# A change to a kernel

A Trainium2 kernel in raw Bass. Each change is traced through the code before it is run; then its result is given, and at the end why.

## The inputs

From the reference program:

~~~python
D_MODEL = 1024
BATCH = 1
SEQ = 1024
DEPTH = 1
DEC_BATCH = 1
DEC_SEQ = 64
PAST_LEN = 1024
CHUNK = 64
N_META = 16
HEAD_DIM = 64
A_HEADS = D_MODEL // HEAD_DIM
A_KV_HEADS = A_HEADS // 8
WINDOW = 128
WIN_CHUNKS = WINDOW // CHUNK
B_HEADS = D_MODEL // HEAD_DIM
B_KV_HEADS = 1
IDX_HEADS = 8
IDX_DIM = 64
TOPK_MAX = 256
Q_BLOCK = 128
INDEX_SCALE = (IDX_HEADS * IDX_DIM) ** -0.5
D_FF = 4 * D_MODEL
META_SLOTS = 2 * A_KV_HEADS + 2 * B_KV_HEADS
SPLIT_SIZES = (A_HEADS * HEAD_DIM, A_KV_HEADS * HEAD_DIM, A_KV_HEADS * HEAD_DIM,
               B_HEADS * HEAD_DIM, B_KV_HEADS * HEAD_DIM, B_KV_HEADS * HEAD_DIM,
               IDX_HEADS * IDX_DIM, IDX_DIM, IDX_HEADS, D_MODEL, D_MODEL)
D_IN = (A_HEADS + 2 * A_KV_HEADS + B_HEADS + 2 * B_KV_HEADS) * HEAD_DIM + IDX_HEADS * IDX_DIM + IDX_DIM + IDX_HEADS + 2 * D_MODEL
EPS = 1e-6
kernel_name = "hybrid_swa_sink_dsa_stream_step"
_drawn_inputs = setup_inputs
def setup_inputs(seed: int = 0) -> dict:
    key = jax.random.key(seed)
    ks = jax.random.split(key, 20)
    f32 = jnp.float32
    win = min(WINDOW, PAST_LEN)
    nrm = lambda k, shape, sc=1.0: jax.random.normal(k, shape, f32) * sc
    gain = lambda k: 1.0 + 0.05 * jax.random.normal(k, (DEPTH, D_MODEL), f32)
    return {
        "x_prompt": nrm(ks[0], (BATCH, SEQ, D_MODEL)),
        "x_sample": nrm(ks[1], (DEC_BATCH, DEC_SEQ, D_MODEL)),
        "cache_k_a": nrm(ks[2], (DEPTH, DEC_BATCH, win, A_KV_HEADS, HEAD_DIM)),
        "cache_v_a": nrm(ks[3], (DEPTH, DEC_BATCH, win, A_KV_HEADS, HEAD_DIM)),
        "cache_k_b": nrm(ks[4], (DEPTH, DEC_BATCH, PAST_LEN, B_KV_HEADS, HEAD_DIM)),
        "cache_v_b": nrm(ks[5], (DEPTH, DEC_BATCH, PAST_LEN, B_KV_HEADS, HEAD_DIM)),
        "cache_ki_b": nrm(ks[6], (DEPTH, DEC_BATCH, PAST_LEN, IDX_DIM)),
        "cache_meta": nrm(ks[7], (DEPTH, DEC_BATCH, N_META, META_SLOTS, HEAD_DIM)),
        "meta_tokens": nrm(ks[8], (N_META, D_MODEL)),
        "g_pre_mix": gain(ks[9]),
        "w_in": nrm(ks[10], (DEPTH, D_MODEL, D_IN), D_MODEL ** -0.5),
        "attn_sinks": nrm(ks[11], (DEPTH, A_HEADS), 0.5),
        "w_o": nrm(ks[12], (DEPTH, D_MODEL, D_MODEL), D_MODEL ** -0.5),
        "g_post_mix": gain(ks[13]),
        "g_pre_mlp": gain(ks[14]),
        "w_up": nrm(ks[15], (DEPTH, D_MODEL, D_FF), D_MODEL ** -0.5),
        "w_down": nrm(ks[16], (DEPTH, D_FF, D_MODEL), D_FF ** -0.5),
        "g_post_mlp": gain(ks[17]),
    }
def setup_inputs(seed=0):
    import zlib
    import numpy as np
    out = dict(_drawn_inputs(seed))
    spreads = {}
    factors = {'attn_sinks': 6.13}
    for name, (base, spread) in spreads.items():
        noise = np.random.default_rng([zlib.crc32(name.encode()), seed]).standard_normal(out[name].shape)
        drawn = base * np.exp(spread * noise) if base else spread * noise
        out[name] = __import__('jax').numpy.asarray(drawn.astype(out[name].dtype))
    for name, factor in factors.items():
        out[name] = (out[name] * factor).astype(out[name].dtype)
    return out
~~~

## The kernel

This version passes the check below. Parts that the changes do not touch are left out, as marked.

~~~python
from contextlib import ExitStack
import concourse.bass as bass
from concourse import mybir
F32 = mybir.dt.float32
F32R = mybir.dt.float32r
ALU = mybir.AluOpType
ACT = mybir.ActivationFunctionType
P = 128
D = 1024
KT = D // P
HD = 64
HEADS = 16
CHUNK = 64
N_PROMPT, N_SAMPLE, N_META = 1024, 64, 16
N_QUERY = N_PROMPT + N_SAMPLE
N_TOK = N_QUERY + N_META
TILES = 9
# ... lines 18 to 20 left out
IDX_HEADS = 8
# ... lines 22 to 24 left out
INDEX_SCALE = (IDX_HEADS * HD) ** -0.5
# ... lines 26 to 30 left out
FAR = 1e30
TAKEN = -3.4e38
UNSEEN = -3.0e38
def slope(h):
    return 2.0 ** (-8.0 * (h + 1) / HEADS)
def tile_rows(t):
    return P if t < SAMPLE_TILE else N_SAMPLE
def tile_tokens(t):
    return P if t < SAMPLE_TILE else N_SAMPLE + N_META
# ... lines 40 to 46 left out
def refine_rstd(dve, step, n, out, rstd, mean_sq, work):
    dve.tensor_scalar(work, rstd, rstd, mean_sq, ALU.mult, ALU.mult).then_inc(step, 1)
    dve.wait_ge(step, n + 1)
    dve.tensor_scalar(work, work, -0.5, 1.5, ALU.mult, ALU.add).then_inc(step, 1)
    dve.wait_ge(step, n + 2)
    dve.tensor_tensor(out, rstd, work, ALU.mult).then_inc(step, 1)
    dve.wait_ge(step, n + 3)
def input_norm(nc, top, c, xT, ps, x_prompt, x_sample, meta_tokens, g_pre_mix):
    xT_hi, xT_lo = xT
    with ExitStack() as ctx:
        sb = lambda n, s, d=F32: ctx.enter_context(nc.sbuf_tensor(n, s, d))
        sem = lambda n: top.enter_context(nc.semaphore(n))
# ... lines 59 to 79 left out
        with nc.Block() as block:
            @block.sync
            def _(sp):
                sp.dma_start(gain[:], g_pre_mix[0:1, :].to_broadcast([P, D])).then_inc(gains_loaded, 16)
                for t in range(TILES):
# ... lines 85 to 89 left out
                    else:
                        sp.dma_start(dst[0:N_SAMPLE], x_sample[0]).then_inc(x_loaded[t % 2], 16)
                        sp.dma_start(dst[N_SAMPLE:N_SAMPLE + N_META], meta_tokens).then_inc(x_loaded[t % 2], 16)
# ... lines 93 to 126 left out
            def _(dve):
# ... lines 128 to 137 left out
                for t in range(TILES):
# ... lines 139 to 141 left out
                    dve.tensor_scalar(mean_sq[:n, t:t + 1], sum_sq[:n, t:t + 1], 1.0 / D, EPS, ALU.mult, ALU.add).then_inc(rstd_ready, 1)
# ... lines 143 to 149 left out
                    dve.scalar_tensor_tensor(out=x_norm[:n, t % 2, :], in0=x_in[:n, t % 2, :], scalar=rstd[:n, t:t + 1],
                                             in1=gain[:n, :], op0=ALU.mult, op1=ALU.mult).then_inc(normed, 1)
                    if t >= 1:
                        split_lo(t - 1)
                split_lo(TILES - 1)
            @block.tensor
            def _(pe):
                pe.wait_ge(const_ready, 2)
                for t in range(TILES):
                    n = tile_tokens(t)
                    pe.wait_ge(normed, t + 1)
                    for g in range(2):
                        u = 2 * t + g
                        if u >= 4:
                            pe.wait_ge(lo_done, u - 3)
                        for k in range(4):
                            last = pe.transpose(ps[:, u % 4, k * P:k * P + n],
                                                x_norm[:n, t % 2, (4 * g + k) * P:(4 * g + k + 1) * P],
                                                c["ident"][:n, :n])
                        last.then_inc(transposed, 1)
TOKEN_MAJOR, GATE, FEATURE_MAJOR = "token-major", "gate", "feature-major"
CHUNKS = [(TOKEN_MAJOR, T_COLS)]
CHUNKS += [(FEATURE_MAJOR, [(QI, 512)])]
CHUNKS += [(FEATURE_MAJOR, [(QB + 512 * j, 512)]) for j in range(2)]
CHUNKS += [(FEATURE_MAJOR, [(QA + 512 * j, 512)]) for j in range(2)]
CHUNKS += [(GATE, [(GA + 512 * j, 512)]) for j in range(4)]
QT_ROW = {QA: 0, QA + 512: 512, QB: 1024, QB + 512: 1536, QI: 2048}
TOK_BLOCKS = [(0, 364), (364, 362), (726, 362)]
INDEX_TILES = [8, 7, 6, 5, 4, 3, 2]
INDEX_CHUNK = 2
def keys_seen(t):
    return P * (t + 1) if t < SAMPLE_TILE else PAST + N_SAMPLE
def groups_of(c):
    kind = CHUNKS[c][0]
    if kind == FEATURE_MAJOR:
        return [(f, t0, n) for f in range(4) for t0, n in TOK_BLOCKS]
    rows = tile_tokens if kind == TOKEN_MAJOR else tile_rows
    return [(None, t * P, rows(t)) for t in range(TILES)]
# ... lines 188 to 194 stand in the diff
        sem = lambda n: top.enter_context(nc.semaphore(n))
        w_raw = sb("w_raw", [P, RAW, 512])
        w_hi = sb("w_hi", [P, 2, KT, 512], F32R)
        w_lo = sb("w_lo", [P, 2, KT, 512], F32R)
        stage = sb("stage", [P, STAGE, 512])
        w_idx = sb("w_idx", [P, TILES, IDX_HEADS])
        kp = sb("kp", [P, 2, N_PROMPT], F32R)
        ks = sb("ks", [P, 2, N_QUERY], F32R)
        rel = sb("rel", [P, 2, N_QUERY])
# ... lines 204 to 213 stand in the diff
        group_done, group_out = sem("p2_group_done"), sem("p2_group_out")
        wi_copied = sem("p2_wi_copied")
        stored = [sem(f"p2_stored{i}") for i in range(STAGE)]
        k_loaded, k_turned, k_hi_done, k_lo_done = (sem(f"p2_k_{n}") for n in ("loaded", "turned", "hi_done", "lo_done"))
        q_loaded, q_hi_done, q_lo_done = sem("p2_q_loaded"), sem("p2_q_hi_done"), sem("p2_q_lo_done")
        idx_done, rel_done, weighted, added = sem("p2_idx_done"), sem("p2_rel_done"), sem("p2_weighted"), sem("p2_added")
# ... lines 220 to 231 stand in the diff
        with nc.Block() as block:
            @block.sync
            def _(sp):
                def store(ch, g):
                    kind, segs = CHUNKS[ch]
                    f, t0, n = groups_of(ch)[g]
                    u = GROUP_BASE[ch] + g
                    sp.wait_ge(group_out, u + 1)
                    src = stage[:, u % STAGE, :]
                    if kind == TOKEN_MAJOR:
                        sp.dma_start(t_scr[t0:t0 + n, :], src[:n, 0:T_WIDTH]).then_inc(stored[u % STAGE], 16)
                    elif kind == GATE:
                        col = segs[0][0] - GA
                        sp.dma_start(gate_scr[t0:t0 + n, col:col + 512], src[:n, :]).then_inc(stored[u % STAGE], 16)
                    else:
                        row = QT_ROW[segs[0][0]] + f * P
                        sp.dma_start(q_scr[row:row + P, t0:t0 + n], src[:, 0:n]).then_inc(stored[u % STAGE], 16)
                def all_stored(ch):
                    for u in range(GROUP_BASE[ch + 1] - STAGE, GROUP_BASE[ch + 1]):
                        sp.wait_ge(stored[u % STAGE], stores(u))
                def load_q(i):
                    t = INDEX_TILES[i]
                    r = tile_rows(t)
                    src = q_scr[2048:2560, t * P:t * P + r].rearrange("(h d) n -> d h n", d=HD)
                    for half in range(2):
                        sp.dma_start(q_raw[half * HD:(half + 1) * HD, :, 0:r], src).then_inc(q_loaded, 16)
# ... lines 258 to 264 stand in the diff
                for ch in range(N_CH):
                    for g in range(len(groups_of(ch))):
                        store(ch, g)
                        if INDEX_CHUNK <= ch < INDEX_CHUNK + len(INDEX_TILES) - 1 and g == 3:
                            i = ch - INDEX_CHUNK + 1
                            sp.wait_ge(q_lo_done, i)
                            load_q(i)
                    if ch == 0:
                        all_stored(0)
                        for half in range(2):
                            sp.dma_start(k_raw[:, 0:8, half, :],
                                         t_scr[0:N_PROMPT, T_KI:T_KI + HD].rearrange("(j p) d -> p j d", p=P)).then_inc(k_loaded, 16)
                            sp.dma_start(k_raw[:, 8:16, half, :],
                                         cache_ki_b[0, 0].rearrange("(j p) d -> p j d", p=P)).then_inc(k_loaded, 16)
                            sp.dma_start(k_raw[0:N_SAMPLE, 16, half, :],
                                         t_scr[N_PROMPT:N_QUERY, T_KI:T_KI + HD]).then_inc(k_loaded, 16)
                    if ch == 1:
                        all_stored(1)
                        load_q(0)
# ... lines 284 to 291 stand in the diff
                    ch, k = divmod(n, KT)
                    if n >= RAW:
                        act.wait_ge(w_lo_done, n - RAW + 1)
                    col = 0
                    for c0, w in CHUNKS[ch][1]:
                        act.dma_start(w_raw[:, n % RAW, col:col + w], w_in[0, k * P:(k + 1) * P, c0:c0 + w])\
                           .then_inc(w_loaded[n % RAW], 16)
                        col += w
                def split_hi(n):
                    ch, k = divmod(n, KT)
                    w = unit_cols(ch)
                    act.wait_ge(w_loaded[n % RAW], w_loads(n))
                    if ch >= 2:
                        act.wait_ge(group_done, GROUP_BASE[ch - 1])
                    act.activation(w_hi[:, ch % 2, k, 0:w], w_raw[:, n % RAW, 0:w], ACT.Copy).then_inc(w_hi_done, 1)
                    if n + RAW - 1 < N_CH * KT and n >= 1:
                        load_unit(n + RAW - 1)
                def evacuate(ch, g):
                    kind, segs = CHUNKS[ch]
                    f, t0, n = groups_of(ch)[g]
                    u = GROUP_BASE[ch] + g
                    act.wait_ge(group_done, u + 1)
                    if u >= STAGE:
                        act.wait_ge(stored[u % STAGE], stores(u - STAGE))
                    dst = stage[:, u % STAGE, :]
                    bank = ps[:, u % BANKS, :]
                    if kind == TOKEN_MAJOR:
                        t = t0 // P
                        act.activation(w_idx[:n, t, :], bank[:n, T_WI:T_WI + IDX_HEADS], ACT.Copy, scale=INDEX_SCALE)\
                           .then_inc(wi_copied, 1)
                        act.activation(dst[:n, 0:T_WIDTH], bank[:n, 0:T_WIDTH], ACT.Copy).then_inc(group_out, 1)
                    elif kind == GATE:
                        act.activation(dst[:n, :], bank[:n, :], ACT.Sigmoid).then_inc(group_out, 1)
                    elif segs[0][0] == QI:
                        act.activation(dst[:, 0:n], bank[:, 0:n], ACT.Copy).then_inc(group_out, 1)
                    else:
                        pair = (QT_ROW[segs[0][0]] % D) // P + f
                        act.activation(dst[:, 0:n], bank[:, 0:n], ACT.Copy,
                                       scale=c["q_scale"][:, pair:pair + 1]).then_inc(group_out, 1)
                def keys_hi(j):
                    _, tiles, n, dst, col = K_GROUPS[j]
                    act.wait_ge(k_turned, j + 1)
                    act.activation(dst[:, 0, col:col + tiles * n], ps[:, 4, 0:tiles * n], ACT.Copy).then_inc(k_hi_done, 1)
                def queries_hi(i):
                    r = tile_rows(INDEX_TILES[i])
                    act.wait_ge(q_loaded, 32 * (i + 1))
                    if i >= 1:
                        act.wait_ge(idx_done, IDX_HEADS * i)
                    act.activation(q_st[:, :, 0:r], q_raw[:, :, 0:r], ACT.Copy).then_inc(q_hi_done, 1)
                def relu(i, h):
                    n, r = keys_seen(INDEX_TILES[i]), tile_rows(INDEX_TILES[i])
                    v = IDX_HEADS * i + h
                    act.wait_ge(idx_done, v + 1)
# ... lines 345 to 351 stand in the diff
                for n in range(RAW):
                    load_unit(n)
                for n in range(KT):
                    split_hi(n)
                for ch in range(N_CH):
                    i = ch - INDEX_CHUNK
                    if 0 <= i < len(INDEX_TILES):
                        queries_hi(i)
                    for g in range(len(groups_of(ch))):
                        evacuate(ch, g)
                        if g < KT and ch + 1 < N_CH:
# ... lines 363 to 370 stand in the diff
                    ch, k = divmod(n, KT)
# ... lines 372 to 379 stand in the diff
                def queries_lo(i):
                    r = tile_rows(INDEX_TILES[i])
                    pool.wait_ge(q_hi_done, i + 1)
                    pool.wait_ge(w_lo_done, KT * (i + INDEX_CHUNK + 1))
                    pool.wait_ge(added, IDX_HEADS * i)
                    pool.tensor_tensor(q_st[HD:, :, 0:r], q_raw[HD:, :, 0:r], q_st[HD:, :, 0:r].bitcast(F32),
                                       ALU.subtract).then_inc(q_lo_done, 1)
                def add_head(i, h):
                    t = INDEX_TILES[i]
                    n, r = keys_seen(t), tile_rows(t)
                    v = IDX_HEADS * i + h
# ... lines 391 to 400 stand in the diff
                        pool.tensor_tensor(out, out, rel[:r, v % 2, 0:n], ALU.add).then_inc(added, 1)
                pool.iota(dist[:], pattern=[[-1, N_PROMPT + P]], base=N_PROMPT, channel_multiplier=1,
                          allow_small_or_imprecise_dtypes=True).then_inc(dist_iota, 1)
                for n in range(KT):
                    split_lo(n)
                for ch in range(N_CH):
                    i = ch - INDEX_CHUNK
                    if 0 <= i < len(INDEX_TILES):
                        queries_lo(i)
# ... lines 410 to 429 stand in the diff
                                      dst[:, 0, col:col + tiles * n].bitcast(F32), ALU.subtract).then_inc(k_lo_done, 1)
# ... lines 431 to 440 stand in the diff
                        dve.max(top8[:r], work).then_inc(dve_step, 1)
                        dve.wait_ge(dve_step, steps + 1)
                        dve.match_replace(work, top8[:r], work, TAKEN).then_inc(dve_step, 1)
                        dve.wait_ge(dve_step, steps + 2)
                        steps += 2
# ... lines 446 to 454 stand in the diff
                    kind = CHUNKS[ch][0]
                    f, t0, n = groups_of(ch)[g]
                    u = GROUP_BASE[ch] + g
                    if u >= BANKS:
                        pe.wait_ge(group_out, u - BANKS + 1)
                    for k in range(KT):
                        x_hi, x_lo = xT_hi[:, k, t0:t0 + n], xT_lo[:, k, t0:t0 + n]
                        if kind == FEATURE_MAJOR:
                            wh, wl = w_hi[:, ch % 2, k, f * P:(f + 1) * P], w_lo[:, ch % 2, k, f * P:(f + 1) * P]
                            out, terms = ps[:, u % BANKS, 0:n], ((wh, x_hi), (wh, x_lo), (wl, x_hi))
                        else:
                            w = unit_cols(ch)
                            wh, wl = w_hi[:, ch % 2, k, 0:w], w_lo[:, ch % 2, k, 0:w]
                            out, terms = ps[:n, u % BANKS, 0:w], ((x_hi, wh), (x_hi, wl), (x_lo, wh))
                        for j, (a, b) in enumerate(terms):
                            last = pe.matmul(out, a, b, start=(k == 0 and j == 0), stop=(k == KT - 1 and j == 2))
                    last.then_inc(group_done, 1)
                def turn_keys(j):
                    first, tiles, n, _, _ = K_GROUPS[j]
                    if j == 0:
                        pe.wait_ge(k_loaded, 16 * 6)
                    if j >= 1:
                        pe.wait_ge(k_lo_done, j)
                    for a in range(tiles):
                        last = pe.transpose(ps[:, 4, a * n:(a + 1) * n],
                                            k_raw[:n, first + a, :, :].rearrange("p u d -> p (u d)"), c["ident"][:n, :n])
                    last.then_inc(k_turned, 1)
                def index_scores(i, h):
                    t = INDEX_TILES[i]
                    n, r = keys_seen(t), tile_rows(t)
                    v = IDX_HEADS * i + h
                    if h == 0:
                        pe.wait_ge(q_lo_done, i + 1)
                    if i == 0 and h == 0:
                        pe.wait_ge(k_lo_done, len(K_GROUPS))
                    if v >= 1:
                        pe.wait_ge(rel_done, v)
                    keys = kp if t < SAMPLE_TILE else ks
                    for n0 in range(0, n, 512):
                        n1 = min(n, n0 + 512)
                        for part in range(2):
                            last = pe.matmul(ps_idx[:r, n0:n1], q_st[:, h, 0:r], keys[:, part, n0:n1],
                                             start=(part == 0), stop=(part == 1))
                    last.then_inc(idx_done, 1)
                for ch in range(N_CH):
                    pe.wait_ge(w_lo_done, KT * (ch + 1))
                    i = ch - INDEX_CHUNK
                    for g in range(len(groups_of(ch))):
# ... lines 503 to 510 stand in the diff
    return N_META + (band_width(t) if branch == 0 else keys_seen(t))
def key_tiles(branch, t):
    w = key_columns(branch, t)
    tiles = [(0, N_META, 0)]
    if branch == 0 and t == SAMPLE_TILE:
        return tiles + [(N_META, P, 1), (w - P, P, 2)]
    if branch == 0:
        return tiles + [(N_META + P * j, P, t + j + 1 - (t > 0)) for j in range(band_width(t) // P)]
    if t == SAMPLE_TILE:
        return tiles + [(N_META + P * j, P, j + 1) for j in range(8)] + [(w - P, P, 9)]
    return tiles + [(N_META + P * j, P, j + 1) for j in range(t + 1)]
KV_COPIES = 13
def attention_operands(nc, top, c, ps, kv, t_scr, caches, attn_sinks):
    cache_k_a, cache_v_a, cache_k_b, cache_v_b, cache_meta = caches
    with ExitStack() as ctx:
        sb = lambda n, s, d=F32: ctx.enter_context(nc.sbuf_tensor(n, s, d))
        sem = lambda n: top.enter_context(nc.semaphore(n))
        prompt = slice(0, N_PROMPT)
        new = slice(N_PROMPT, N_QUERY)
        meta = slice(N_QUERY, N_TOK)
        tiled = lambda a: a.rearrange("(j p) d -> p j d", p=P)
        T_KV = T_KI
        raw_p = sb("raw_p", [P, 8, T_KV])
        raw_m = sb("raw_m", [N_META, T_KV])
        raw_cm = sb("raw_cm", [N_META, T_KV])
        raw_n = sb("raw_n", [P, T_KV])
        raw_ca = sb("raw_ca", [P, 2, 2 * HD])
        raw_cb = sb("raw_cb", [P, 2, 8, HD])
        k_twice = sb("k_twice", [P, 43, 2, HD])
        SETS = []
        def add_set(k, v, tiles, k_col, v_col, cached=None):
            cols = (slice(k_col, k_col + HD), slice(v_col, v_col + HD))
            if cached is None:
                SETS.append((k, v, tiles, None, [(raw_m[:, q], raw_p[:, :, q], None) for q in cols]))
# ... lines 545 to 554 left out
        for s, (_, _, m, last, _) in enumerate(SETS):
            GROUPS.append((s, 0, 1, N_META, 0))
            for j in range(0, m, 4):
                GROUPS.append((s, 1 + j, min(4, m - j), P, N_META + P * j))
            if last:
                GROUPS.append((s, 1 + m, 1, last, N_META + P * m))
# ... lines 561 to 567 left out
        def value_parts(s):
            _, _, m, last, (_, (v_meta, v_tiles, v_new)) = SETS[s]
            parts = [(slice(0, N_META), 0, 1, v_meta.unsqueeze(1)), (slice(0, P), 1, m, v_tiles)]
# ... lines 571 to 573 left out
        with nc.Block() as block:
            def set_loaded(eng, s):
                eng.wait_ge(prompt_loaded, 16 * PROMPT_LOADS)
                if SETS[s][3]:
                    eng.wait_ge(sample_loaded, 16 * SAMPLE_LOADS)
# ... lines 579 to 588 left out
            def _(pool):
                pool.iota(kv["dist_a"][:, N_META:], pattern=[[-1, 2 * P]], base=P, channel_multiplier=1,
# ... lines 591 to 604 left out
            def _(act):
# ... lines 606 to 613 left out
                for s in range(len(SETS)):
                    set_loaded(act, s)
                    for rows, slot, n, src in value_parts(s):
                        act.activation(SETS[s][1][rows, slot:slot + n, 0:HD], src, ACT.Copy).then_inc(v_hi_done, 1)
            @block.vector
            def _(dve):
# ... lines 620 to 624 left out
                dve.scalar_tensor_tensor(out=da[:, N_META:], in0=da[:, N_META:], scalar=-1.0, in1=da[:, N_META:],
                                         op0=ALU.mult, op1=ALU.max).then_inc(dist_step, 1)
                dve.memset(da[:, 0:N_META], 0.0).then_inc(dist_step, 1)
                dve.memset(da0[:, 0:N_META], 0.0).then_inc(dist_step, 1)
                dve.wait_ge(dist_step, 3)
                dve.memset(da[0:CHUNK, N_META + 3 * CHUNK:N_META + 4 * CHUNK], FAR).then_inc(dist_step, 1)
                dve.memset(da[CHUNK:P, N_META:N_META + CHUNK], FAR).then_inc(dist_step, 1)
                dve.wait_ge(dist_step, 5)
                dve.tensor_copy(da0[:, N_META:], da[:, N_META + P:])
                dve.wait_ge(sinks_loaded, 16)
                for h in range(HEADS):
                    dve.tensor_scalar(kv["sinks_scaled"][:, h:h + 1], sinks[:, h:h + 1], 1.0 / slope(h), None, ALU.mult)
# ... lines 637 to 641 left out
                for s in range(len(SETS)):
                    for rows, slot, n, src in value_parts(s):
                        done += 1
                        dve.wait_ge(v_hi_done, done)
                        dve.tensor_tensor(SETS[s][1][rows, slot:slot + n, HD:P], src,
                                          SETS[s][1][rows, slot:slot + n, 0:HD].bitcast(F32), ALU.subtract)
# ... lines 648 to 658 left out
def attention(nc, top, c, ps, kv, q_scr, gate_scr, dist_scr, merged_scr, t_scr, caches, outs):
    with ExitStack() as ctx:
        sb = lambda n, s, d=F32: ctx.enter_context(nc.sbuf_tensor(n, s, d))
        sem = lambda n: top.enter_context(nc.semaphore(n))
        SECTIONS = [(t, branch) for t in range(TILES) for branch in range(2)]
        UNITS = len(SECTIONS) * HEADS
        MAX_W = N_META + N_QUERY
# ... lines 666 to 711 left out
        def keys(t, branch, h):
# ... lines 713 to 718 left out
            band0 = N_META + P * max(t - 1, 0)
            return [(kv["k_a_p"][:, g], 0, 0, N_META), (kv["k_a_p"][:, g], band0, N_META, band_width(t))]
# ... lines 721 to 724 left out
        with nc.Block() as block:
            @block.sync
            def _(sp):
# ... lines 728 to 735 left out
                def load_dist(t):
# ... lines 737 to 739 left out
                    sp.dma_start(dist_b[:r, t % 2, 0:w], dist_scr[t, 0:r, 0:w]).then_inc(dist_loaded[t % 2], 16)
# ... lines 741 to 751 left out
                tail = slice(N_PROMPT - WINDOW, N_PROMPT)
# ... lines 753 to 755 left out
                copy(flat(outs["k_b_prompt"]), t_scr[0:N_PROMPT, T_KB:T_KB + HD])
                copy(flat(outs["v_b_prompt"]), t_scr[0:N_PROMPT, T_VB:T_VB + HD])
                copy(outs["ki_b_prompt"][0, 0], t_scr[0:N_PROMPT, T_KI:T_KI + HD])
                copy(flat(outs["meta_prompt"]), t_scr[N_QUERY:N_TOK, 0:T_KI])
                copy(outs["k_a_sample"][0, 0, 0:WINDOW - N_SAMPLE], caches[0][0, 0, N_SAMPLE:WINDOW])
                copy(outs["v_a_sample"][0, 0, 0:WINDOW - N_SAMPLE], caches[1][0, 0, N_SAMPLE:WINDOW])
                copy(flat(outs["k_a_sample"])[WINDOW - N_SAMPLE:], t_scr[N_PROMPT:N_QUERY, T_KA:T_KA + 2 * HD])
                copy(flat(outs["v_a_sample"])[WINDOW - N_SAMPLE:], t_scr[N_PROMPT:N_QUERY, T_VA:T_VA + 2 * HD])
                copy(flat(outs["k_b_sample"]), t_scr[N_PROMPT:N_QUERY, T_KB:T_KB + HD])
                copy(flat(outs["v_b_sample"]), t_scr[N_PROMPT:N_QUERY, T_VB:T_VB + HD])
                copy(outs["ki_b_sample"][0, 0], t_scr[N_PROMPT:N_QUERY, T_KI:T_KI + HD])
# ... lines 767 to 779 left out
            def _(pool):
# ... lines 781 to 787 left out
                def merge(t):
# ... lines 789 to 793 left out
                    pool.tensor_tensor(merged[:r, :], mixed[:r, 0, :], gates[:r, 0:D], ALU.mult).then_inc(merge_step, 1)
                    pool.wait_ge(merge_step, 3 * t + 1)
                    pool.tensor_tensor(mixed[:r, 1, :], mixed[:r, 1, :], gates[:r, D:], ALU.mult).then_inc(merge_step, 1)
                    pool.wait_ge(merge_step, 3 * t + 2)
                    pool.tensor_tensor(merged[:r, :], merged[:r, :], mixed[:r, 1, :], ALU.add).then_inc(merge_step, 1)
# ... lines 799 to 857 left out
            def _(dve):
                def subtract_distance(u):
# ... lines 860 to 865 left out
                    if branch == 1:
                        dist, start = dist_b[:r, t % 2, :], UNSEEN
                    else:
                        dist = (kv["dist_a0"] if t == 0 else kv["dist_a"])[:r, :]
                        start = kv["sinks_scaled"][:r, h:h + 1]
                    chunks = score_chunks(u)
                    for j, (c0, c1) in enumerate(chunks):
                        x = CHUNK_BASE[u] + j
                        dve.wait_ge(scored, x + 1)
                        dve.tensor_tensor_reduce(probs[:r, u % 3, c0:c1], ps[:r, x % 3, 0:c1 - c0], dist[:, c0:c1], 1.0, start,
# ... lines 876 to 878 left out
                    if len(chunks) == 1:
                        dve.tensor_scalar(neg, top_val[:r, u % 2, 0:1], -slope(h), None, ALU.mult).then_inc(neg_ready, 1)
                    else:
                        n = len(chunks)
                        dve.tensor_scalar(top_all[:r, 0:n], top_val[:r, u % 2, 0:n], -slope(h), None, ALU.mult, ALU.min,
# ... lines 884 to 893 left out
                def sink_argument(half):
# ... lines 895 to 897 left out
                    dve.tensor_tensor(sink_e[:r, 0, hs], kv["sinks"][:r, hs], top_neg[:r, 0, hs], ALU.add).then_inc(sink_in, 1)
                def invert(half, sinks):
# ... lines 900 to 902 left out
                    if branch == 0:
                        dve.wait_ge(sink_done, sinks)
                        dve.tensor_tensor(sums[:r, 0, hs], sums[:r, 0, hs], sink_e[:r, 0, hs], ALU.add).then_inc(sum_ready, 1)
                        dve.wait_ge(sum_ready, sinks)
                    dve.reciprocal(inv[:r, branch, hs], sums[:r, branch, hs]).then_inc(inv_ready, 1)
                def normalise(half):
# ... lines 909 to 917 left out
                    dve.tensor_tensor(out, src, scale, ALU.mult).then_inc(normed, 1)
# ... lines 919 to 932 left out
            def _(pe):
                def score(u):
# ... lines 935 to 938 left out
                    for j, (c0, c1) in enumerate(score_chunks(u)):
# ... lines 940 to 942 left out
                        for k, k0, at, n in keys(t, branch, h):
                            a, b = max(at, c0), min(at + n, c1)
                            if a >= b:
                                continue
                            for part in range(2):
                                last = pe.matmul(ps[:r, x % 3, a - c0:b - c0], q_st[:, branch, h, 0:r],
# ... lines 949 to 963 left out
                def weigh_values(p):
# ... lines 965 to 971 left out
                    for j, (_, rows, slot) in enumerate(tiles):
                        for part, pt in enumerate((pt_hi, pt_lo)):
                            last = pe.matmul(ps[:, PV_BANK, 0:2 * r], v[0:rows, slot, :], pt[0:rows, p % 2, j, :, 0:r],
# ... lines 975 to 987 left out
                for u in range(UNITS + 6):
                    if u < UNITS:
                        score(u)
# ... lines 991 to 996 left out
def attention_buffers(ctx, top, nc):
    sb = lambda n, s, d=F32: ctx.enter_context(nc.sbuf_tensor(n, s, d))
    return {
        "stored": top.enter_context(nc.semaphore("p3_kv_stored")),
        "k_b_p": sb("k_b_p", [P, 2, N_META + N_PROMPT], F32R), "k_b_s": sb("k_b_s", [P, 2, N_META + N_QUERY], F32R),
        "k_a_p": sb("k_a_p", [P, 2, 2, N_META + N_PROMPT], F32R),
        "k_a_s": sb("k_a_s", [P, 2, 2, N_META + WINDOW + N_SAMPLE], F32R),
        "v_b_p": sb("v_b_p", [P, 9, P], F32R), "v_b_s": sb("v_b_s", [P, 10, P], F32R),
        "v_a_p": sb("v_a_p", [P, 2, 9, P], F32R), "v_a_s": sb("v_a_s", [P, 2, 3, P], F32R),
        "dist_a": sb("dist_a", [P, N_META + 2 * P]), "dist_a0": sb("dist_a0", [P, N_META + P]),
        "sinks": sb("sinks", [P, HEADS]), "sinks_scaled": sb("sinks_scaled", [P, HEADS]),
    }
def output_mix(nc, top, c, x2T, ps, merged_scr, w_o, x_prompt, x_sample, g_post_mix, g_pre_mlp, x1_scr):
    x2T_hi, x2T_lo = x2T
    RAW = 4
    UNITS = 2 * KT
    with ExitStack() as ctx:
        sb = lambda n, s, d=F32: ctx.enter_context(nc.sbuf_tensor(n, s, d))
        sem = lambda n: top.enter_context(nc.semaphore(n))
        w_raw = sb("wo_raw", [P, RAW, 512])
# ... lines 1017 to 1028 left out
        w_loaded = [sem(f"p4_w_loaded{i}") for i in range(RAW)]
# ... lines 1030 to 1045 left out
        with nc.Block() as block:
# ... lines 1047 to 1074 left out
            def _(pool):
                for n in range(UNITS):
# ... lines 1077 to 1079 left out
                    pool.tensor_tensor(w_lo[at], w_raw[:, n % RAW, :], w_hi[at].bitcast(F32), ALU.subtract).then_inc(w_lo_done, 1)
                    pool.wait_ge(w_lo_done, n + 1)
                for t in range(TILES):
# ... lines 1083 to 1085 left out
                    pool.tensor_tensor(x1[:r, t % 2, :], x1[:r, t % 2, :], x_in[:r, t % 2, :], ALU.add).then_inc(x1_ready, 1)
                    pool.wait_ge(x1_ready, t + 1)
            @block.scalar
            def _(act):
                def load_w(n):
                    k, half = n % KT, n // KT
                    if n >= RAW:
                        act.wait_ge(w_lo_done, n - RAW + 1)
                    act.dma_start(w_raw[:, n % RAW, :], w_o[0, k * P:(k + 1) * P, 512 * half:512 * half + 512])\
                       .then_inc(w_loaded[n % RAW], 16)
# ... lines 1096 to 1111 left out
                for n in range(RAW):
                    load_w(n)
                merged_hi(0)
                for n in range(UNITS):
                    act.wait_ge(w_loaded[n % RAW], 16 * (n // RAW + 1))
                    k, half = n % KT, n // KT
                    act.activation(w_hi[:, k, 512 * half:512 * half + 512], w_raw[:, n % RAW, :], ACT.Copy).then_inc(w_hi_done, 1)
                    if 1 <= n and n + RAW - 1 < UNITS:
                        load_w(n + RAW - 1)
# ... lines 1121 to 1132 left out
            def _(dve):
                def rstd(t, which):
# ... lines 1135 to 1138 left out
                    dve.tensor_scalar(one("mean_sq"), one("sum_sq"), 1.0 / D, EPS, ALU.mult, ALU.add).then_inc(rstd_ready, 1)
# ... lines 1140 to 1152 left out
                def scale_product(t):
# ... lines 1154 to 1158 left out
                    dve.scalar_tensor_tensor(out=x1[:r, t % 2, :], in0=product(t), scalar=s, in1=g_post[:r, :],
                                             op0=ALU.mult, op1=ALU.mult).then_inc(scaled, 1)
                def norm_x1(t):
# ... lines 1162 to 1165 left out
                    dve.scalar_tensor_tensor(out=x_norm[:r, t % 2, :], in0=x1[:r, t % 2, :], scalar=s, in1=g_pre[:r, :],
                                             op0=ALU.mult, op1=ALU.mult).then_inc(normed, 1)
# ... lines 1168 to 1223 left out
def mlp(nc, top, c, x2T, ps, w_up, w_down, g_post_mlp, x1_scr, y_prompt, y_sample):
# ... lines 1225 to 1234 left out
    with ExitStack() as ctx:
        sb = lambda n, s, d=F32: ctx.enter_context(nc.sbuf_tensor(n, s, d))
        sem = lambda n: top.enter_context(nc.semaphore(n))
# ... lines 1238 to 1244 left out
        hid_hi = sb("hid_hi", [P, FT, N_QUERY], F32R)
        hid_lo = sb("hid_lo", [P, FT, N_QUERY], F32R)
# ... lines 1247 to 1256 left out
        down_done, added, cleared = sem("p5_down_done"), sem("p5_added"), sem("p5_cleared")
# ... lines 1258 to 1264 left out
        with nc.Block() as block:
# ... lines 1266 to 1299 left out
            def _(pool):
# ... lines 1301 to 1317 left out
                for t in range(TILES):
# ... lines 1319 to 1321 left out
                    pool.tensor_tensor(total[:r, t, :], total[:r, t, :], x1_in[:r, t % 2, :], ALU.add).then_inc(y_ready, 1)
                    pool.wait_ge(y_ready, t + 1)
            @block.scalar
            def _(act):
# ... lines 1326 to 1356 left out
                for t in range(TILES):
                    r = tile_rows(t)
                    act.wait_ge(added, (N_CH - 1) * N_DOWN + 2 * t + 2)
# ... lines 1360 to 1364 left out
            def _(dve):
                def square_hidden(j):
                    for g in range(N_UP + 1):
                        if g < N_UP:
                            h = hidden[:, g % 2, 0:UP_GROUPS[g][2]]
                            dve.wait_ge(relu_done, j * N_UP + (g + 1))
                            dve.tensor_tensor(h, h, h, ALU.mult).then_inc(squared_done, 1)
# ... lines 1372 to 1376 left out
                def add_down(j, g):
# ... lines 1378 to 1381 left out
                    dve.tensor_tensor(out, out, ps[:r, UP_BANKS + g % DOWN_BANKS, :], ALU.add).then_inc(added, 1)
                def scale_total(t):
# ... lines 1384 to 1387 left out
                    dve.tensor_scalar(one("mean_sq"), one("sum_sq"), 1.0 / D, EPS, ALU.mult, ALU.add).then_inc(rstd_ready, 1)
                    dve.wait_ge(rstd_ready, 2 * t + 2)
                    refine_rstd(dve, refined, 3 * t, one("rstd"), one("rstd_0"), one("mean_sq"), one("newton"))
                    dve.scalar_tensor_tensor(out=total[:r, t, :], in0=total[:r, t, :], scalar=one("rstd"), in1=gain[:r, :],
                                             op0=ALU.mult, op1=ALU.mult).then_inc(scaled, 1)
                dve.memset(total[:], 0.0).then_inc(cleared, 1)
                dve.wait_ge(cleared, 1)
                with dve.Fori(0, N_CH - 1) as j:
                    dve.wait_ge(added, j * N_DOWN)
# ... lines 1397 to 1399 left out
                dve.wait_ge(added, (N_CH - 1) * N_DOWN)
# ... lines 1401 to 1410 left out
            def _(pe):
                def chunk(j, first=False):
# ... lines 1413 to 1426 left out
                    for g, (t, half) in enumerate(DOWN_GROUPS):
# ... lines 1428 to 1431 left out
                        if g >= DOWN_BANKS:
                            pe.wait_ge(added, j * N_DOWN + (g - DOWN_BANKS + 1))
                        elif not first:
                            pe.wait_ge(added, (j - 1) * N_DOWN + (N_DOWN - DOWN_BANKS + g + 1))
# ... lines 1436 to 1445 left out
def streaming_step(nc, a, o):
    scratch = lambda name, shape: nc.dram_tensor(name, shape, F32).ap()
    t_scr = scratch("t_scr", (N_TOK, T_WIDTH))
    q_scr = scratch("q_scr", (2 * D + IDX_HEADS * HD, N_QUERY))
    gate_scr = scratch("gate_scr", (N_QUERY, 2 * D))
    dist_scr = scratch("dist_scr", (TILES, P, N_META + N_QUERY))
    merged_scr = scratch("merged_scr", (N_QUERY, D))
    x1_scr = scratch("x1_scr", (N_QUERY, D))
    caches = [a[n] for n in ("cache_k_a", "cache_v_a", "cache_k_b", "cache_v_b", "cache_meta")]
    with ExitStack() as top:
        c = constants(lambda n, s: top.enter_context(nc.sbuf_tensor(n, s, F32)))
        ps = top.enter_context(nc.psum_tensor("ps", [P, 8, 512], F32))
        with ExitStack() as ctx:
            xT = [ctx.enter_context(nc.sbuf_tensor(n, [P, KT, N_TOK], F32R)) for n in ("xT_hi", "xT_lo")]
            input_norm(nc, top, c, xT, ps, a["x_prompt"], a["x_sample"], a["meta_tokens"], a["g_pre_mix"])
            projection(nc, top, c, xT, ps, a["w_in"], a["cache_ki_b"], t_scr, q_scr, gate_scr, dist_scr)
        with ExitStack() as ctx:
            kv = attention_buffers(ctx, top, nc)
            attention_operands(nc, top, c, ps, kv, t_scr, caches, a["attn_sinks"])
            attention(nc, top, c, ps, kv, q_scr, gate_scr, dist_scr, merged_scr, t_scr, caches, o)
        with ExitStack() as ctx:
            x2T = [ctx.enter_context(nc.sbuf_tensor(n, [P, KT, N_QUERY], F32R)) for n in ("x2T_hi", "x2T_lo")]
# ... lines 1468 to 1472 left out
_OUTS = [("y_prompt", (1, N_PROMPT, D)), ("y_sample", (1, N_SAMPLE, D)),
         ("k_a_prompt", (1, 1, WINDOW, 2, HD)), ("v_a_prompt", (1, 1, WINDOW, 2, HD)),
         ("k_b_prompt", (1, 1, N_PROMPT, 1, HD)), ("v_b_prompt", (1, 1, N_PROMPT, 1, HD)),
         ("ki_b_prompt", (1, 1, N_PROMPT, HD)), ("meta_prompt", (1, 1, N_META, 6, HD)),
# ... lines 1477 to 1493 left out
~~~

## The check

Each version is built for the chip and then run in the instruction-level simulator with its race detector on. The run must end, and the outputs must be finite and agree with the reference within bounds. A version can fail by a data race, a semaphore race, a deadlock, NaN or inf, wrong values, a read of memory that it has not written, or a refusal by the build. The simulator fills memory that was never written with NaN and refuses most reads of bytes that still belong to an earlier tile.

## Change 1, to the kernel above

~~~diff
--- before.py
+++ after.py
@@ -188,7 +188,7 @@
 GROUP_BASE = [sum(len(groups_of(i)) for i in range(c)) for c in range(len(CHUNKS) + 1)]
 def projection(nc, top, c, xT, ps, w_in, cache_ki_b, t_scr, q_scr, gate_scr, dist_scr):
     xT_hi, xT_lo = xT
-    RAW, STAGE, BANKS = 4, 3, 4
+    RAW, STAGE, BANKS, SCORES = 4, 3, 4, 4
     N_CH = len(CHUNKS)
     with ExitStack() as ctx:
         sb = lambda n, s, d=F32: ctx.enter_context(nc.sbuf_tensor(n, s, d))
@@ -204,10 +204,9 @@
         k_raw = rel[:].rearrange("p a b -> p (a b)").rearrange("p (j u d) -> p j u d", u=2, d=HD)
         q_raw = sb("q_raw", [P, IDX_HEADS, P])
         q_st = sb("q_st", [P, IDX_HEADS, P], F32R)
-        score = sb("score", [P, 2, N_QUERY])
+        score = sb("score", [P, SCORES, N_META + N_QUERY])
         top8 = sb("top8", [P, 8])
         dist = sb("dist", [P, N_PROMPT + P])
-        masked = sb("masked", [P, 2, N_META + N_QUERY])
         ps_idx = ps[:, 5:8, :].rearrange("p b n -> p (b n)")
         w_loaded = [sem(f"p2_w_loaded{i}") for i in range(RAW)]
         w_hi_done, w_lo_done = sem("p2_w_hi_done"), sem("p2_w_lo_done")
@@ -220,12 +219,22 @@
         dist_iota, dist_ready = sem("p2_dist_iota"), sem("p2_dist_ready")
         dve_step = sem("p2_dve_step")
         mask_ready = sem("p2_mask_ready")
-        mask_stored = [sem("p2_mask_stored0"), sem("p2_mask_stored1")]
+        mask_stored = [sem(f"p2_mask_stored{i}") for i in range(SCORES)]
         def w_loads(n):
             first = sum(16 * len(T_COLS) for m in range(n % RAW, min(n + 1, KT), RAW))
             return first + sum(16 for m in range(n % RAW, n + 1, RAW) if m >= KT)
         def stores(u):
             return 16 * (u // STAGE + 1)
+        MASKS = 2 + len(INDEX_TILES)
+        def mask_slot(n):
+            return (n + 2) % SCORES
+        def slot_free(eng, n):
+            if n >= SCORES:
+                eng.wait_ge(mask_stored[mask_slot(n)], 16 * (n // SCORES))
+        def index_groups(i):
+            if i == 0:
+                return {g: [2 * (g - 3), 2 * (g - 3) + 1] for g in range(3, 7)}
+            return {g: [g - 1] for g in range(1, IDX_HEADS + 1)}
         def unit_cols(ch):
             return sum(n for _, n in CHUNKS[ch][1])
         K_GROUPS = [(0, 4, P, kp, 0), (4, 4, P, kp, 512), (8, 4, P, ks, 0), (12, 4, P, ks, 512), (16, 1, N_SAMPLE, ks, PAST)]
@@ -258,7 +267,8 @@
                 def store_mask(n, t):
                     sp.wait_ge(mask_ready, n + 1)
                     w = N_META + keys_seen(t)
-                    sp.dma_start(dist_scr[t, 0:tile_rows(t), 0:w], masked[:tile_rows(t), n % 2, 0:w]).then_inc(mask_stored[n % 2], 16)
+                    sp.dma_start(dist_scr[t, 0:tile_rows(t), 0:w], score[:tile_rows(t), mask_slot(n), 0:w])\
+                      .then_inc(mask_stored[mask_slot(n)], 16)
                 store_mask(0, 0)
                 store_mask(1, 1)
                 mask_at = {4: [0], 6: [1], 7: [2], 8: [3], 9: [4, 5, 6]}
@@ -284,8 +294,8 @@
                     for i in mask_at.get(ch, []):
                         store_mask(i + 2, INDEX_TILES[i])
                 all_stored(N_CH - 1)
-                sp.wait_ge(mask_stored[0], 16 * 5)
-                sp.wait_ge(mask_stored[1], 16 * 4)
+                for n in range(MASKS - SCORES, MASKS):
+                    sp.wait_ge(mask_stored[mask_slot(n)], 16 * (n // SCORES + 1))
             @block.scalar
             def _(act):
                 def load_unit(n):
@@ -345,7 +355,8 @@
                     if v >= 2:
                         act.wait_ge(added, v - 1)
                     act.activation(rel[:r, v % 2, 0:n], ps_idx[:r, 0:n], ACT.Relu).then_inc(rel_done, 1)
-                    act.wait_ge(wi_copied, TILES)
+                    if i == 0:
+                        return
                     act.wait_ge(rel_done, v + 1)
                     act.activation(rel[:r, v % 2, 0:n], rel[:r, v % 2, 0:n], ACT.Copy,
                                    scale=w_idx[:r, INDEX_TILES[i], h:h + 1]).then_inc(weighted, 1)
@@ -363,8 +374,9 @@
                             split_hi((ch + 1) * KT + g)
                         if ch == 1 and 1 <= g <= len(K_GROUPS):
                             keys_hi(g - 1)
-                        if 0 <= i < len(INDEX_TILES) and 1 <= g <= IDX_HEADS:
-                            relu(i, g - 1)
+                        if 0 <= i < len(INDEX_TILES):
+                            for h in index_groups(i).get(g, []):
+                                relu(i, h)
             @block.gpsimd
             def _(pool):
                 def split_lo(n):
@@ -372,8 +384,9 @@
                     w = unit_cols(ch)
                     pool.wait_ge(w_hi_done, n + 1)
                     i = ch - 1 - INDEX_CHUNK
+                    if 1 <= i < len(INDEX_TILES):
+                        pool.wait_ge(added, IDX_HEADS * i + max(k - 1, 0))
                     if 0 <= i < len(INDEX_TILES):
-                        pool.wait_ge(added, IDX_HEADS * i + max(k - 1, 0))
                         pool.wait_ge(q_lo_done, i + 1)
                     pool.tensor_tensor(w_lo[:, ch % 2, k, 0:w], w_raw[:, n % RAW, 0:w], w_hi[:, ch % 2, k, 0:w].bitcast(F32),
                                        ALU.subtract).then_inc(w_lo_done, 1)
@@ -391,10 +404,9 @@
                     pool.wait_ge(weighted, v + 1)
                     pool.wait_ge(w_lo_done, KT * (i + INDEX_CHUNK + 1) + min(h + 2, KT))
                     pool.wait_ge(q_lo_done, i + 1)
-                    out = score[:r, i % 2, 0:n]
+                    out = score[:r, mask_slot(i + 2), N_META:N_META + n]
                     if h == 0:
-                        if i >= 2:
-                            pool.wait_ge(mask_ready, i + 1)
+                        slot_free(pool, i + 2)
                         pool.tensor_copy(out, rel[:r, v % 2, 0:n]).then_inc(added, 1)
                     else:
                         pool.wait_ge(added, v)
@@ -410,20 +422,20 @@
                     for g in range(IDX_HEADS + 1):
                         if g < KT and ch + 1 < N_CH:
                             split_lo((ch + 1) * KT + g)
-                        if 0 <= i < len(INDEX_TILES) and 1 <= g:
+                        if 1 <= i < len(INDEX_TILES) and 1 <= g:
                             add_head(i, g - 1)
             @block.vector
             def _(dve):
                 dve.wait_ge(dist_iota, 1)
                 dve.scalar_tensor_tensor(out=dist[:], in0=dist[:], scalar=-1.0, in1=dist[:], op0=ALU.mult,
                                          op1=ALU.max).then_inc(dist_ready, 1)
-                dve.memset(masked[:, :, 0:N_META], 0.0).then_inc(dist_ready, 1)
+                dve.memset(score[:, :, 0:N_META], 0.0).then_inc(dist_ready, 1)
                 dve.wait_ge(dist_ready, 2)
                 for t in range(2):
                     n = keys_seen(t)
-                    dve.tensor_copy(masked[:, t, N_META:N_META + n], dist[:, N_PROMPT - t * P:N_PROMPT - t * P + n]).then_inc(dve_step, 1)
+                    dve.tensor_copy(score[:, mask_slot(t), N_META:N_META + n], dist[:, N_PROMPT - t * P:N_PROMPT - t * P + n]).then_inc(dve_step, 1)
                     dve.wait_ge(dve_step, t + 1)
-                    dve.memset(masked[0:CHUNK, t, N_META + n - CHUNK:N_META + n], FAR).then_inc(mask_ready, 1)
+                    dve.memset(score[0:CHUNK, mask_slot(t), N_META + n - CHUNK:N_META + n], FAR).then_inc(mask_ready, 1)
                 for j, (_, tiles, n, dst, col) in enumerate(K_GROUPS):
                     dve.wait_ge(k_hi_done, j + 1)
                     dve.tensor_tensor(dst[:, 1, col:col + tiles * n], ps[:, 4, 0:tiles * n],
@@ -431,10 +443,21 @@
                 steps = 2
                 for i, t in enumerate(INDEX_TILES):
                     n, r = keys_seen(t), tile_rows(t)
-                    work = score[:r, i % 2, 0:n]
+                    slot = mask_slot(i + 2)
+                    work = score[:r, slot, N_META:N_META + n]
+                    if i == 0:
+                        dve.wait_ge(wi_copied, TILES)
+                        for h in range(IDX_HEADS):
+                            dve.wait_ge(rel_done, h + 1)
+                            if h == 0:
+                                dve.tensor_scalar(work, rel[:r, h % 2, 0:n], w_idx[:r, t, h:h + 1], None, ALU.mult).then_inc(added, 1)
+                            else:
+                                dve.wait_ge(added, h)
+                                dve.scalar_tensor_tensor(out=work, in0=rel[:r, h % 2, 0:n], scalar=w_idx[:r, t, h:h + 1], in1=work,
+                                                         op0=ALU.mult, op1=ALU.add).then_inc(added, 1)
                     dve.wait_ge(added, IDX_HEADS * (i + 1))
                     if t < SAMPLE_TILE:
-                        dve.memset(score[0:CHUNK, i % 2, n - CHUNK:n], UNSEEN).then_inc(dve_step, 1)
+                        dve.memset(score[0:CHUNK, slot, N_META + n - CHUNK:N_META + n], UNSEEN).then_inc(dve_step, 1)
                         steps += 1
                         dve.wait_ge(dve_step, steps)
                     for _ in range(TOPK // 8):
@@ -446,9 +469,8 @@
                     dve.tensor_scalar(work, work, TAKEN, FAR, ALU.not_equal, ALU.mult).then_inc(dve_step, 1)
                     steps += 1
                     dve.wait_ge(dve_step, steps)
-                    dve.wait_ge(mask_stored[i % 2], 16 * (i // 2 + 1))
                     c0 = N_PROMPT - t * P
-                    dve.tensor_tensor(masked[:r, i % 2, N_META:N_META + n], work, dist[:r, c0:c0 + n], ALU.max).then_inc(mask_ready, 1)
+                    dve.tensor_tensor(work, work, dist[:r, c0:c0 + n], ALU.max).then_inc(mask_ready, 1)
             @block.tensor
             def _(pe):
                 def group(ch, g):
@@ -503,8 +525,9 @@
                         group(ch, g)
                         if ch == 1 and 1 <= g <= len(K_GROUPS):
                             turn_keys(g - 1)
-                        if 0 <= i < len(INDEX_TILES) and 1 <= g <= IDX_HEADS:
-                            index_scores(i, g - 1)
+                        if 0 <= i < len(INDEX_TILES):
+                            for h in index_groups(i).get(g, []):
+                                index_scores(i, h)
 def band_width(t):
     return P if t == 0 else (2 * P if t < SAMPLE_TILE else WINDOW + N_SAMPLE)
 def key_columns(branch, t):
~~~

### Trace

1. The hunks in order.
- Constants: `SCORES = 4` is added.
- Buffers: `score` becomes [P, 4, 1104] and `masked` goes.
- Semaphores and helpers: `mask_stored` becomes four semaphores, and `MASKS`, `mask_slot`, `slot_free` and `index_groups` appear.
- SP: `store_mask` reads `score` at `mask_slot(n)`, and the closing waits become a loop.
- ACT: `relu` loses its `wi_copied` wait and returns early for `i == 0`. The head schedule comes from `index_groups`.
- Pool: the `added` wait in `split_lo` starts at `i >= 1`. `add_head` writes the new slot, and head addition starts at `i >= 1`.
- DVE: the first two masks go into `score`. Tile 0 of the index list gets its own weighted sum, with increments of `added`. The final max is in place.
- PE: `index_scores` follows `index_groups`.

2. Slots. `mask_slot(n)` is `(n + 2) % 4`, so n = 0..8 gives 2, 3, 0, 1, 2, 3, 0, 1, 2. Does the reuse wait match the stores? For n = 4 (i = 2), `slot_free` asks `mask_stored[2] >= 16`, which is the store of mask 0. For n = 8 it asks 32, the stores of masks 0 and 4. At the end, n = 5, 6, 7 ask 32 on slots 3, 0, 1, and n = 8 asks 48 on slot 2; those slots receive 2, 2, 2 and 3 stores. The counts agree.

3. Extents and first writes. The widest mask is the sample tile: 16 + 1088 = 1104 columns, the exact slot width. The leading 16 columns of all four slots are set by `dve.memset(score[:, :, 0:N_META], 0.0)`, followed by `dve.wait_ge(dist_ready, 2)`. SP reads only after `mask_ready`. `score` plus `masked` took 17536 bytes per partition and `score` now takes 17664, a growth of 128 bytes, too small to pursue without a total.

4. The chunk-2 schedule, i = 0. `index_groups(0)` gives g = 3: heads 0, 1; g = 4: 2, 3; g = 5: 4, 5; g = 6: 6, 7. Chunk 2 has 12 groups, so all eight heads run. PE issues score 0 after `q_lo_done >= 1` and `k_lo_done >= 5`. Score 1 needs `rel_done >= 1`, which ACT supplies from `relu(0, 0)`. ACT's `relu(0, 2)` needs `added >= 1`.

5. Who gives `added` for i = 0? DVE: it waits `wi_copied >= 9`, then `rel_done >= 1`, and increments `added` with the `tensor_scalar`. Heads 1 to 7 wait `added >= h` and take it to 8. Their inputs are SBUF tensors with a [P, 1] scalar, legal for VectorE. `rel` slot `v % 2` is rewritten only after `added >= v - 1`, so DVE's read of it is complete. Pool cannot interleave its own increments, because `queries_lo(1)` waits `added >= 8` before any `add_head`. That semaphore's two producers are ordered.

6. The removed wait `act.wait_ge(wi_copied, TILES)`: can ACT read `w_idx` in `relu(1, 0)` before its own earlier writes land? ACT passed `relu(0, 2)`, which needed `added >= 1`, which DVE gave only after `wi_copied >= 9`. The order is carried through DVE.

7. Pool in chunk 2. It passes `queries_lo(0)`, then runs `split_lo(24..31)` with `q_lo_done >= 1` only, bringing `w_lo_done` to 32. No `add_head` runs for i = 0. In chunk 3, `queries_lo(1)` needs `q_hi_done >= 2`, `w_lo_done >= 32` and `added >= 8`; all arrive. `split_lo(32)` and `split_lo(33)` have k = 0 and 1 and ask `added >= 8`. Both pass, giving `w_lo_done = 34`.

8. `add_head(1, 0)` comes next on Pool, with v = 8 * 1 + 0 = 8. Its unchanged line is `pool.wait_ge(weighted, v + 1)`, so it needs `weighted >= 9`. Who increments `weighted`? Only the second activation of `relu`: `scale=w_idx[...]).then_inc(weighted, 1)`. For i = 0 that line is now skipped by
`if i == 0:` / `return`.
The DVE replacement increments `added`, not `weighted`. So after chunk 2, `weighted` is 0, where the old code had 8.

9. Can ACT raise it to 9 on its own in chunk 3?
- `relu(1, 0)`, v = 8: `added >= 7` holds with 8, so `weighted` becomes 1.
- `relu(1, 1)`, v = 9: `added >= 8` holds, so `weighted` becomes 2.
- `relu(1, 2)`, v = 10: asks `added >= 9`.

The ninth `added` can only come from Pool's `add_head(1, 0)`, which is waiting for `weighted >= 9`. DVE at i = 1 only waits for `added >= 16` and adds nothing there. So ACT waits on Pool and Pool waits on ACT, with `weighted` stuck at 2 and `added` at 8.

10. Could another line free it? The projection's body is fully printed between the listing and the diff, and no other line increments `weighted`. PE stops at `index_scores(1, 3)` for `rel_done >= 11`, or earlier on groups whose banks ACT no longer evacuates. SP then stops on `group_out`. No engine holds a wait that a timer or a DMA could meet. The cycle is independent of timing.

11. The remaining changed places. The in-place `tensor_tensor(work, work, dist, ALU.max)` follows a wait on `dve_step`, and `mask_ready` guards the store. `store_mask` for n = 2 is reached only at chunk 4, after the stall. Nothing in these places yields an earlier fault.

12. Weighing. Slots, widths, the `w_idx` order and the shared `added` hold. The `weighted` threshold counts eight increments that the early return removed, so the run is expected to stall in chunk 3 on every schedule. The forecast is a hang.

Verdict before the run: it deadlocks (chance of passing: 3 in 100).

### Result

The version deadlocked.

~~~text
DeadlockException: Deadlock detected!
simulate(): machine quiescent with 52 timeline(s) still parked — deadlock:
  core 0 I-1053: parked on SemWait { wait: SyncWait { sync_type: semaphore, id: 118, ant_name: Some("p2_w_lo_done"), wait_mode: sem_ge_imm, wait_value: Some(35), wait_reg: None }, receive_overhead_ns: 4 }
  core 0 I-1810: parked on SemWait { wait: SyncWait { sync_type: semaphore, id: 134, ant_name: Some("p2_weighted"), wait_mode: sem_ge_imm, wait_value: Some(9), wait_reg: None }, receive_overhead_ns: 8 }
  core 0 I-2430: parked on SemWait { wait: SyncWait { sync_type: semaphore, id: 135, ant_name: Some("p2_added"), wait_mode: sem_ge_imm, wait_value: Some(16), wait_reg: None }, receive_overhead_ns: 7 }
[cut]
~~~

## Trying a fix

Steps 8 and 9 found this: Pool's `p2_weighted` wait is 9 and DVE's `p2_added` wait 16. One correction: `p2_w_lo_done` 35 is ACT's `load_unit(38)`, before `relu(1, 2)`, while Pool stands at 34. The message is cut. The threshold must omit eight skipped increments.

~~~diff
--- before.py
+++ after.py
@@ -402,5 +402,5 @@
                     n, r = keys_seen(t), tile_rows(t)
                     v = IDX_HEADS * i + h
-                    pool.wait_ge(weighted, v + 1)
+                    pool.wait_ge(weighted, v + 1 - IDX_HEADS)
                     pool.wait_ge(w_lo_done, KT * (i + INDEX_CHUNK + 1) + min(h + 2, KT))
                     pool.wait_ge(q_lo_done, i + 1)
~~~

Pool's first `add_head` has v = 8 and now asks `weighted >= 1`, which `relu(1, 0)` supplies; its last, v = 55, asks 48, the six remaining tiles' total. `split_lo(34)` and `split_lo(35)` can then follow, freeing ACT's `load_unit(38)`. DVE gets its 16. The patch adds no storage. The risk is what chunk 3 hid: slot reuse, in-place masks and late stores; their counts and ordering agree, so passing is likely. Chance of passing: 91 in 100.

The patched version passed the check.

The pass confirms that the lowered threshold ends the stall; slots, in-place masks and stores passed together, not singly, and the patched version was not run on a chip. It cures the fault and gives up nothing of the change. Of the two splits that the forecast names before `load_unit(38)`, `split_lo(34)` alone suffices to free it: it brings `w_lo_done` to 35. The code shows no other place to mend.

## Why change 1 failed

The rule, from the code and the message: a wait must not ask for more than the increments that can precede it. Before the change, `relu` ran its second activation for every index tile, so counting from the first tile was exact. The same waits would hang a chip; the Trainium skill's page Debugging Trainium Hangs lists an unsatisfiable set of semaphore waits as a cause of hangs.

The trace in hindsight. Step 8 decided it. Step 9's values, `weighted` 2 and `added` 8, fit the code, but it walks ACT on to `relu(1, 2)`, which is not reached, as the try's cause corrects. The cycle with Pool stands either way.

Step 7 is false in "with `q_lo_done >= 1` only": `split_lo` also waits `w_hi_done` at `n + 1`.

The patched version's pass supports the changes judged in steps 2 to 6 and 11. No second fault showed.

To carry over. When a change removes increments of a cumulative semaphore, recompute every wait threshold on that semaphore that still counts them, as `v + 1` did here.
